# Transformer block with recurrent and attention mixing, then a gated feed-forward network

A Trainium2 kernel in Tile, and a series of changes to it. Each change is traced through the code, then its result is given.

The kernel runs one block over 512 tokens of width 1024: normalisation, a gated recurrent branch beside 16-head attention, an output projection, and a gated feed-forward with a final norm. Each fp32 operand of `mm3` is split into a high and a low part, and `mm3` adds three matmuls into PSUM. Weight chunks listed in `chunks` are mostly loaded by DMA into "raw" tiles and split into "whl" tiles; `prefetch`, running ahead, makes them in list order, and `weights` hands them out. Several products use block sums of the weights; those for `w_ffn_out` are kept in the DRAM tiles `out_kept`, partly by `out_half` calls that `spare_work` places in the feed-forward unit loop, and are read back by `out_sums`. Tracked dependencies and slot releases order the engines, and `manual_schedule` keeps the named engines in program order.

## The inputs

The reference program's inputs, by name, type and shape:

~~~text
x: float32 [1, 512, 1024]
norm_mix_g: float32 [1, 1024]
w_in: float32 [1, 1024, 7168]
b_merge: float32 [1, 2048]
rel_table: float32 [1, 16, 257]
w_attn_out: float32 [1, 1024, 1024]
conv_w: float32 [1, 4, 1024]
conv_b: float32 [1, 1024]
w_rg_r: float32 [1, 16, 64, 64]
b_rg_r: float32 [1, 1024]
w_rg_i: float32 [1, 16, 64, 64]
b_rg_i: float32 [1, 1024]
rg_lambda: float32 [1, 1024]
w_rnn_out: float32 [1, 1024, 1024]
w_o: float32 [1, 1024, 1024]
norm_ffn_g: float32 [1, 1024]
w_ffn_in: float32 [1, 1024, 5632]
w_ffn_out: float32 [1, 2816, 1024]
final_norm_g: float32 [1024]
~~~

## The kernel

This version passes the check below. Parts that the changes do not touch are left out, as marked.

~~~python
from contextlib import ExitStack
import concourse.bass as bass
import concourse.tile as tile
from concourse import mybir
from concourse._compat import with_exitstack
from concourse.masks import make_identity
F32 = mybir.dt.float32
F32R = mybir.dt.float32r
AF = mybir.ActivationFunctionType
ALU = mybir.AluOpType
PSUM = bass.MemoryType.PSUM
P = 128
D = 1024
S = 512
KT = D // P
NT = S // P
HEADS = 16
HD = 64
DFF = 2816
FT = DFF // P
MAXREL = 128
EPS = 1e-6
NEG = -1e30
GELU_C = 0.7978845608028654
GELU_A = 0.044715
C_Q, C_K, C_V, C_XR, C_GR, C_GA, C_GB = (i * D for i in range(7))
V_CW, V_CB, V_BR, V_BI, V_LAM, V_BM, V_GF = 0, 32, 40, 48, 56, 64, 80
NV = 88
CW = 256
N_PLAIN = 3
PAIR_TILES = 2 * (11 - N_PLAIN) - (4 - (N_PLAIN - 1))
@with_exitstack
def block_kernel(ctx: ExitStack, tc: tile.TileContext, x, norm_mix_g, w_in, b_merge, rel_table,
# ... lines 34 to 37 left out
    def pool_of(name, bufs=1, side="left"):
        return tc.tile_pool(name=name, bufs=bufs, side=side, reuse_waits="tile")
    def opened(name, bufs=1, side="left"):
        st = ExitStack()
        return st, st.enter_context(pool_of(name, bufs, side))
    top = ctx.enter_context(pool_of("top", 1, "right"))
    top.tile([P, 120], F32, name="top_fill")
    cp = ctx.enter_context(pool_of("cp"))
    cp.tile([P, 8], F32, name="cp_fill")
    wp = ctx.enter_context(pool_of("wp", 2))
    tg_ = ctx.enter_context(pool_of("tg", 2))
    xn_stack, xnp = opened("xnT")
# ... lines 50 to 54 left out
    ps = ctx.enter_context(tc.tile_pool(name="ps", bufs=2, space=PSUM))
    dr = ctx.enter_context(tc.tile_pool(name="dr", bufs=1, space=bass.MemoryType.DRAM))
    def f(ap):
        return ap.bitcast(F32)
    def mm_tile(name, tag="mm"):
        return ps.tile([P, S], F32, tag=tag, bufs=4 if tag == "mm" else 2, name=name)
    def mm3(o, sh, sl, mh, ml, start, stop, parts=False):
        pe.matmul(o, sh, mh, start=start, stop=False, skip_group_check=parts)
        pe.matmul(o, sh, ml, start=False, stop=False, skip_group_check=parts)
        pe.matmul(o, sl, mh, start=False, stop=stop, skip_group_check=parts)
    def split(hi, lo, src):
        act.activation(hi, src, AF.Copy)
        dve.tensor_sub(lo, src, f(hi))
    def split_pair(o, src):
        split(o[:, 0], o[:, 1], src)
    def cols(src, col, width=CW):
        return (src, col, width)
    chunks = []
    index = {}
    def plan(name, *parts, rows=0, kts=KT):
        index[name] = len(chunks)
        chunks.append((name, parts, rows, kts))
    for j in range(0, KT, 2):
# ... lines 78 to 82 left out
    def plan_qk(pr):
        plan(f"qk{pr}", cols(w_in, C_Q + pr * P, P), cols(w_in, C_K + pr * P, P))
    v_groups = ((0, 3), (1, 2))
    v_kinds = ("w11", "t1", "t2", "w22", "t3", "w21", "t4")
    plan_qk(0)
    plan_qk(1)
# ... lines 89 to 96 left out
    for j in range(0, KT, 2):
        plan(f"ya{j}", cols(w_attn_out, j * P))
    o_kinds = ("w11", "w21", "t1", "t2", "w22", "t3", "t4")
    for kind in o_kinds:
        plan(f"o_{kind}")
    f_units = [f"f{w}{n}" for n in range(3) for w in "gu"]
    f_first = ("w11", "w21", "t4", "t1", "t2", "w22", "t3")
    for unit in f_units:
        for kind in f_first if unit == f_units[0] else v_kinds:
            plan(f"{unit}_{kind}")
    plain, paired = list(range(N_PLAIN)), list(range(N_PLAIN, FT // 2))
    def plan_out(cc, i):
        plan(f"fo{cc}_{i}", cols(w_ffn_out, cc * S, S), rows=2 * i * P, kts=2)
    def plan_block(kind, i):
        plan(f"{kind}_{i}", rows=2 * i * P)
    for i in range(FT // 2):
        plan_out(0, i)
    for i in plain[:-2]:
        plan_out(1, i)
    for i in paired:
        plan_block("t12", i)
    for kind in ("t3b", "t4"):
        for i in paired:
            plan_block(kind, i)
    for i in plain[-2:]:
        plan_out(1, i)
    made = []
# ... lines 124 to 126 left out
    def load(name, k):
        _, parts, rows, kts = chunks[index[name]]
        wide = sum(width for *_, width in parts)
        n = min(4 * CW // wide, kts - k)
        at = rows + k * P
        raw = out_raw_home(name) if name[:2] == "fo" else wp.tile([P, n, wide], F32, tag="raw", bufs=3, name=f"raw_{name}_{k}")
# ... lines 133 to 138 left out
    barrier = ["o_w11"]
    spare = [None]
    out_count = [0]
    out_room = [None]
    raw_count = [0]
    def out_raw_home(name):
        n = raw_count[0] = raw_count[0] + (out_room[0] is not None)
        pl, bufs = (out_room[0], 2) if n % 5 in (2, 4) else (wp, 3)
        return pl.tile([P, 2, S], F32, tag="raw", bufs=bufs, name=f"raw_{name}")
    def out_home(name):
        n = out_count[0] = out_count[0] + 1
        pl, bufs = (wp, 4) if n % 7 in (1, 2, 3, 4) else (out_room[0], 3)
        return pl.tile([P, 2, 2, S], F32R, tag="whl", bufs=bufs, name=f"whl_{name}")
    lows = []
    def high_first(hi, lo, src):
        act.activation(hi, src, AF.Copy)
        lows.append(lambda: dve.tensor_sub(lo, src, f(hi)))
    def low_parts(n=0):
        while len(lows) > n:
            lows.pop(0)()
    out_kept = {i: dr.tile([2, P, D], F32, name=f"out_t{i}") for i in paired}
    out_raw, t4_raw = [], {}
    to_keep = list(paired)
    def out_blocks(tiles, i, at=every):
        for n, raw in enumerate(tiles):
            rows = (2 * i + n) * P
            sp.dma_start(out=raw, in_=w_ffn_out[rows:rows + P, :].rearrange("p (c n) -> p c n", c=2)[:, :, at])
        out_raw.append((tiles, i, at))
# ... lines 167 to 175 left out
    def out_half():
        if out_raw:
            out_sums_kept()
        elif halves_left or to_keep:
            if not halves_left:
                i = to_keep.pop(0)
                halves_left.extend((i, slice(lo, lo + CW)) for lo in (0, CW))
            i, at = halves_left.pop(0)
            tiles = [tg_.tile([P, 2, CW], F32, tag="tg", name=f"half_out{i}_{at.start}_{n}")[:] for n in range(2)]
            out_blocks(tiles, i, at)
    def out_sums(name, rows):
        kind, i = name.split("_")
        i = int(i)
        if kind == "t4":
            hl = spare[0].tile([P, 2, S], F32R, tag="act", bufs=13, name=f"whl_{name}")
        else:
            hl = out_home(name)
        if kind == "t4":
            if i not in t4_raw:
                raw = out_raw_home(name)
                for n, i_ in enumerate(paired[i - paired[0]:][:2]):
                    sp.dma_start(out=raw[:, n], in_=out_kept[i_][1, :, 0:S])
                    t4_raw[i_] = raw[:, n]
            raw = t4_raw[i]
        else:
            raw = out_raw_home(name)
# ... lines 202 to 214 left out
    def v_raw(kind, kh, half, u):
        raw = wp.tile([P, 2, S], F32, tag="raw", bufs=3, name=f"raw_v_{kind}_{kh}{half}{u}")
# ... lines 217 to 221 left out
    def v_weight_sums(u):
        b11, b12, b22 = v_raw("t", 0, 0, u), v_raw("t", 0, 1, u), v_raw("t", 1, 1, u)
        t1, t2 = (aw.tile([P, 2, S], F32, tag="v", bufs=4, name=f"v_t{n}_{u}")[:] for n in (1, 2))
        dve.tensor_sub(t1, b12, b11)
        dve.tensor_sub(t2, b22, t1)
        v_t1.append(t1)
        v_t2.append(t2)
    def v_weights(kind):
        hl = [wp.tile([P, 2, 2, S], F32R, tag="whl", bufs=4, name=f"whl_v_{kind}_{u}") for u in range(2)]
        for u in range(2):
            if kind == "t1":
                src = v_t1[u]
            elif kind in ("t2", "t4"):
                src = v_t2[u]
            elif kind == "t3":
                src = v_raw(kind, 0, 0, u)
                tc.keep_in_program_order(dve.tensor_sub(src, v_t2[u], src))
            else:
                src = v_raw(kind, int(kind[1]) - 1, int(kind[2]) - 1, u)
                if kind == "w21":
                    dve.tensor_sub(v_t2[u], src, v_t2[u])
            split(hl[u][:, 0], hl[u][:, 1], src)
        return lambda part, k: hl[k // 2][:, part, k % 2]
    kept_sums = {(w, n): dr.tile([2, P, D], F32, name=f"{w}_t{n}") for w, n in (("o", 1), ("o", 2), ("f", 1), ("f", 2), ("f", 3))}
    kept_parts = {(w, n): dr.tile([2, P, 2 * D], F32, name=f"{w}_hl{n}") for w, n in (("o", 3), ("o", 4), ("f", 4))}
    def kept_block(dst, w, kh, half, u):
        at = kh * S + u * CW
        sp.dma_start(out=dst, in_={"o": w_o, "f": w_ffn_in}[w][at:at + CW, half * S:half * S + S].rearrange("(k p) e -> p k e", p=P))
    def sums_kept(pl, w, u):
        tiles = [pl.tile([P, 2, S], F32R, tag=f"b{n}", name=f"{w}_b{n}_{u}")[:] for n in range(4)]
# ... lines 252 to 261 left out
        for n, hi, lo in ((3, tiles[1], tiles[0]), (4, tiles[3], tiles[2])):
            if (w, n) not in kept_parts:
                continue
            act.activation(hi, f(lo), AF.Copy)
# ... lines 266 to 269 left out
    def kept_weights(w, kind):
        if (w, kind) == ("f", "t4"):
            hl = [[sums_room.tile([P, 2, S], F32R, tag=f"t{1 + u}{part}", bufs=1, name=f"whl_f_t4_{u}{part}") for part in range(2)]
# ... lines 273 to 278 left out
            return lambda part, k: hl[k // 2][part][:, k % 2]
        pl, bufs = (o_room[0], 2) if w == "o" and kind in ("w11", "t2", "t4") else (wp, 4)
        hl = [pl.tile([P, 2, 2, S], F32R, tag="whl", bufs=bufs, name=f"whl_{w}_{kind}_{u}") for u in range(2)]
        for u in range(2):
            if kind[0] == "t" and (w, int(kind[1])) in kept_parts:
                sp.dma_start(out=f(hl[u][:]).rearrange("p a k e -> p (a k e)"), in_=kept_parts[w, int(kind[1])][u])
                continue
            raw = wp.tile([P, 2, S], F32, tag="raw", bufs=3, name=f"raw_{w}_{kind}_{u}")
# ... lines 287 to 293 left out
    def f_side(unit):
        return S if unit[2] != "2" else (DFF - 4 * S) // 2
    def f_raw(unit, kind, kh, side, u):
# ... lines 297 to 299 left out
        raw = pl.tile([P, 2, S], F32, tag="raw", bufs=bufs, name=f"raw_{unit}_{kind}_{kh}{side}{u}")
# ... lines 301 to 303 left out
    def f_sum(unit, n, u, a, b):
        t = f_sums[n, u] = sums_room.tile([P, 2, S], F32, tag=f"t{n}{u}", bufs=1, name=f"t{n}_{unit}_{u}")[:, :, 0:f_side(unit)]
        return dve.tensor_sub(t, a, b)
    def f_weights(unit, kind):
        hl = [wp.tile([P, 2, 2, S], F32R, tag="whl", bufs=4, name=f"whl_{unit}_{kind}_{u}")[:, :, :, 0:f_side(unit)]
# ... lines 309 to 332 left out
    def prefetch(n):
        while len(made) < min(n, len(chunks), index.get(barrier[0], len(chunks))):
# ... lines 335 to 350 left out
            for k in range(0, kts, step):
                n_ = min(step, kts - k)
                if name in extra:
                    hl = extra[name].tile([P, 2, n_, wide], F32R, tag="whl", bufs=4, name=f"whl_{name}_{k}")
                elif name[:2] == "fo":
                    hl = out_home(name)
                else:
                    hl = wp.tile([P, 2, n_, wide], F32R, tag="whl", bufs=4, name=f"whl_{name}_{k}")
# ... lines 359 to 364 left out
            made.append(lambda part, k, at, tiles=tiles, step=step: tiles[k // step][:, part, k % step, at])
    def weights(name, ahead=1):
        prefetch(index[name] + 1 + ahead)
        if index[name] + 1 == len(made):
            low_parts()
        return made[index[name]]
    def project(o, whl, c, xs, lo=0, hi=S):
        n = len(xs)
        for k in range(n):
            at = slice(c * P, (c + 1) * P)
            mm3(o[:, lo:hi], whl(0, k, at), whl(1, k, at),
                xs[k][:, 0, lo:hi], xs[k][:, 1, lo:hi], k == 0, k == n - 1)
    xt = [nm.tile([P, D], F32, name=f"x{t}") for t in range(NT)]
    for t in range(2):
        sp.dma_start(out=xt[t][:], in_=x[t * P:(t + 1) * P, :])
    idle = tg_.tile([P, S], mybir.dt.bfloat16, tag="tg", name="idle")
    dve.memset(idle[:], 0.0)
    busy = ps.tile([P, S], F32, tag="mm", bufs=4, name="busy")
    for _ in range(16):
        pe.matmul(busy[:], idle[:, 0:P], idle[:], start=True, stop=True)
    gm_r = nm.tile([8, P], F32, name="gm_r")
    act.dma_start(out=gm_r[:], in_=norm_mix_g.rearrange("(t p) -> t p", p=P))
    ident = cp.tile([P, P], F32, name="ident")
    make_identity(nc, ident[:])
    eps_t = cp.tile([P, 1], F32, name="eps_t")
    dve.memset(eps_t[:], EPS)
    warm = cp.tile([P, 1], F32, name="warm")
# ... lines 392 to 397 left out
    wrg_raw = nm.tile([P, 8, 2, 64], F32, name="wrg_raw")
# ... lines 399 to 402 left out
    vr = nm.tile([NV, P], F32, name="vr")
# ... lines 404 to 410 left out
    tab = nm.tile([HEADS, 2 * MAXREL + 1], F32, name="tab")
    act.dma_start(out=tab[:], in_=rel_table)
    def rstd(ssq, name):
        sd = cp.tile([P, 1], F32, tag="sd", bufs=4, name=f"sd_{name}")
        act.activation(sd[:], ssq, AF.Sqrt, bias=eps_t[:], scale=1.0 / D)
        rs = cp.tile([P, 1], F32, tag="rs", bufs=4, name=f"rs_{name}")
        dve.reciprocal(rs[:], sd[:])
        return rs
    def norm_half(pl, src, ssq, g, dst, half, name, whole_of, then=None, between=None, order=(0, 2, 4, 6), banks=None):
        xs = []
        for i in range(2):
            t = 2 * half + i
            rs = rstd(ssq[t], f"{name}{t}")
            xsc = pl.tile([P, D], F32, tag="xs", bufs=2, name=f"xs_{name}{t}")
# ... lines 425 to 428 left out
        for jp in order:
            if between:
                between(jp)
            pts = (banks(jp) if banks else
                   [ps.tile([P, 256], F32, tag=tag, bufs=2, name=f"pt_{name}{half}_{jp + j}") for j, tag in enumerate("ts")])
# ... lines 434 to 446 left out
    def features(pl, tag, name):
        t = pl.tile([P, KT, 2, S], F32R, tag=tag, name=name)
        return t, [t[:, k] for k in range(KT)]
    gm_p = ps.tile([P, S], F32, tag="s", bufs=2, name="gm_p")
    pe.transpose(gm_p[:, 0:8], gm_r[:], ident[0:8, 0:8])
    gm = cp.tile([P, 8], F32, name="gm")
    xn_all, xnT = features(xnp, "xn", "xnT")
    vc = cp.tile([P, NV], F32, name="vc")
    hb = cp.tile([P, 32], F32, name="hb")
    gf = vc[:, V_GF:V_GF + 8]
    def vectors():
        vp = ps.tile([P, S], F32, tag="t", bufs=2, name="vp")
        pe.transpose(vp[:, 0:NV], vr[:], ident[0:NV, 0:NV])
        dve.tensor_copy(vc[:], vp[:, 0:NV])
        pool.tensor_scalar(hb[:, 0:16], vc[:, V_BR:V_BR + 16], 0.5, None, ALU.mult)
        pool.tensor_scalar(hb[:, 16:32], vc[:, V_BM:V_BM + 16], 0.5, None, ALU.mult)
    def softplus_neg():
        lam = vc[:, V_LAM:V_LAM + 8]
        al = cp.tile([P, 8], F32, name="sp_al")
        act.activation(al[:], lam, AF.Abs)
        e = cp.tile([P, 8], F32, name="sp_e")
        act.activation(e[:], al[:], AF.Exp, scale=-1.0)
        e2 = cp.tile([P, 8], F32, name="sp_e2")
        dve.tensor_scalar(e2[:], e[:], 2.0, None, ALU.add)
        r = cp.tile([P, 8], F32, name="sp_r")
        dve.reciprocal(r[:], e2[:])
        s = cp.tile([P, 8], F32, name="sp_s")
        pool.tensor_mul(s[:], e[:], r[:])
        s2 = cp.tile([P, 8], F32, name="sp_s2")
        pool.tensor_mul(s2[:], s[:], s[:])
        poly = cp.tile([P, 8], F32, name="sp_p")
# ... lines 478 to 484 left out
        neg = cp.tile([P, 8], F32, name="sp_n")
# ... lines 486 to 488 left out
        sp2 = cp.tile([P, 8], F32, name="sp2")
        pool.tensor_scalar(sp2[:], neg[:], 2.0, None, ALU.mult)
        sp4 = cp.tile([P, 8], F32, name="spm4")
# ... lines 492 to 494 left out
    def junk_of(pl, tag, bufs, name):
        return pl.tile([P, D], F32, tag=tag, bufs=bufs, name=f"junk_{name}")
    def rstds(half):
        q = cp.tile([P, 4], F32, tag="ssq", bufs=4, name=f"ssq{half}")
        sd = cp.tile([P, 2], F32, tag="sd", bufs=4, name=f"sd_mix{half}")
        rs = cp.tile([P, 2], F32, tag="rs", bufs=4, name=f"rs_mix{half}")
# ... lines 501 to 511 left out
        return sd, rs
    def scaled_rows(half, i, xs, rs, at, eng=None):
        dst, src = xs[i][:, at], xt[2 * half + i][:, at]
        if eng is act:
            act.activation(dst, src, AF.Copy, scale=rs[:, i:i + 1])
        else:
            dve.tensor_scalar(dst, src, rs[:, i:i + 1], None, ALU.mult)
    def scaled_first(half):
        xs = [nm.tile([P, D], F32, tag="xs", bufs=2, name=f"xs_mix{2 * half + i}") for i in range(2)]
# ... lines 521 to 525 left out
    def scaled_rest(half, xs, rs):
        scaled_rows(half, 0, xs, rs, high)
        scaled_rows(half, 1, xs, rs, high, act)
    def turned(half, xs, jp):
        pts = [ps.tile([P, 256], F32, tag=tag, bufs=2, name=f"pt_mix{half}_{jp}{tag}") for tag in "ts"]
# ... lines 531 to 538 left out
    def part_of(k, part, half):
        return xnT[k][:, part, half * 256:half * 256 + 256]
    def chunk_in_parts(name):
        tiles = [wp.tile([P, 2, 4, CW], F32R, tag="whl", bufs=4, name=f"whl_{name}_{k}") for k in (0, 4)]
# ... lines 543 to 564 left out
    wrg = rw2.tile([P, 2, 8, P], F32R, bufs=1, name="wrg")
    def gate_weights():
        raw = wrg_raw[:].rearrange("p t a e -> p t (a e)")
        act.activation(wrg[:, 0], raw, AF.Copy)
        pool.tensor_sub(wrg[:, 1], raw, f(wrg[:, 0]))
# ... lines 570 to 600 left out
    ext = nm.tile([HEADS, 640], F32, tag="junk", bufs=1, name="ext")
    ext_d = dr.tile([HEADS, 640], F32, name="ext_d")
# ... lines 603 to 605 left out
    def bias_tile(h):
        b = aw.tile([P, S], F32, tag="bias", bufs=2, name=f"bias{h}")
# ... lines 608 to 616 left out
    def conv_in(j, po_xr):
        xc = rw.tile([P, S], F32, tag="xc", name=f"xc{j}")
        tap = vc[:, V_CW + 24 + j:V_CW + 25 + j]
        act.activation(xc[:], po_xr[:], AF.Identity, bias=vc[:, V_CB + j:V_CB + j + 1], scale=tap)
        return xc
    def conv_taps(j, po_xr, xc):
        for d in range(1, 4):
            at = V_CW + 8 * (3 - d) + j
            dve.scalar_tensor_tensor(xc[:, d:S], po_xr[:, 0:S - d], vc[:, at:at + 1], xc[:, d:S], ALU.mult, ALU.add)
    def conv_out(j, xc):
        xch = rw2.tile([P, 2, S], F32R, tag="xch", name=f"xch{j}")
        act.activation(xch[:, 0], xc[:], AF.Copy)
        pool.tensor_sub(xch[:, 1], xc[:], f(xch[:, 0]))
        return xch
    def rnn_conv(j, po_xr):
        xc = conv_in(j, po_xr)
        conv_taps(j, po_xr, xc)
        return xc, conv_out(j, xc)
    def gelu_in(j, po_gr):
        g = rw.tile([P, S], F32, tag="g", name=f"g{j}")
        act.activation(g[:], po_gr[:], AF.Square, scale=(GELU_C * GELU_A) ** 0.5)
        dve.scalar_tensor_tensor(g[:], g[:], GELU_C, po_gr[:], ALU.add, ALU.mult)
        return g
    def gelu_out(g, po_gr):
        act.activation(g[:], g[:], AF.Tanh)
        dve.scalar_tensor_tensor(g[:], g[:], 1.0, po_gr[:], ALU.add, ALU.mult)
    def rnn_gelu(j, po_gr):
        g = gelu_in(j, po_gr)
        gelu_out(g, po_gr)
        return g
    def rnn_gate_products(j, xch, tag):
        pos = [ps.tile([P, S], F32, tag=tag, bufs=4 if tag == "mm" else 2, name=f"rg{j}_{n}") for n in range(2)]
# ... lines 649 to 654 left out
    def rnn_gates(j, xc, pos, g):
        gates = []
        for n in range(2):
            gt = rw.tile([P, S], F32, tag=f"gt{n}", bufs=(2, 3)[n], name=f"gt{j}_{n}")
# ... lines 659 to 664 left out
        if j % 2 == 0:
            u_pairs.append(rw.tile([P, 2, S], F32, tag="u", bufs=2, name=f"u{j}"))
# ... lines 667 to 670 left out
        a = rw.tile([P, S], F32, tag="a", bufs=3, name=f"a{j}")
# ... lines 672 to 675 left out
    def rnn_scan(j, u, a, ti, g):
# ... lines 677 to 679 left out
        if j % 2 == 0:
            rnn_pairs.append(rnp.tile([P, 2, 2, S], F32R, tag="big", bufs=4, name=f"rnn{j}"))
# ... lines 682 to 705 left out
    def z_tiles(w, js):
        for j in js:
            late = w == "a" and j >= 4
            t = zp.tile([P, 2, S], F32, tag="late" if late else f"z{w}{j}", bufs=2 if late else 1, name=f"z{w}{j}")
            for c in range(2):
                (ta if w == "a" else zB)[j + c] = t[:, c]
# ... lines 712 to 714 left out
    def gate(w, j):
        po = tile_of(f"g{'ab'[w]}{j - j % 2}", j % 2, "t" if j < 2 and w == 0 else "mm")
        act.activation((ta, zB)[w][j], po[:], AF.Tanh, bias=hb[:, 16 + 8 * w + j:17 + 8 * w + j], scale=0.5)
# ... lines 718 to 734 left out
    for j in range(0, KT, 2):
# ... lines 736 to 749 left out
        if j in (0, 2):
            for tags in (("b0", "b1"), ("b2", "b3"))[j > 0:]:
                out_blocks([f(obp.tile([P, 2, S], F32R, tag=tag, name=f"{tag}_out{j}")[:]) for tag in tags], to_keep.pop(0))
# ... lines 753 to 755 left out
    def blocks(ap):
        return ap.rearrange("p (b i) -> p b i", i=P)
    def backwards(ap):
        return blocks(ap)[:, :, ::-1]
    def halves(e):
        own, other = slice(e * HD, e * HD + HD), slice(HD - e * HD, 2 * HD - e * HD)
        return own, other
    qk = {}
    def qk_pool(pr):
        return aw if pr % 2 else qkp
    def q_tile(pr):
        po = mm_tile(f"po_q{pr}")
        project(po, weights(f"qk{pr}"), 0, xnT)
        q = qk_pool(pr).tile([P, 2, S], F32R, tag="qk", bufs=3, name=f"q{pr}")
# ... lines 770 to 775 left out
    def k_tile(pr):
        po = mm_tile(f"po_k{pr}")
        project(po, weights(f"qk{pr}"), 1, xnT)
        kh = qk_pool(pr).tile([P, 2, S], F32R, tag="qk", bufs=3, name=f"kh{pr}")
        kl = qk_pool(pr).tile([P, 2, S], F32R, tag="qk", bufs=3, name=f"kl{pr}")
# ... lines 781 to 796 left out
    def x_block(half, kh, part):
        return xn_all[:, 4 * kh:4 * kh + 4, part, half * 256:half * 256 + 256]
    def x_sums():
        s, s3 = (zp.tile([P, 4, 256], F32, tag="late", bufs=2, name=f"v_s{n}")[:] for n in (1, 3))
        out = {}
        def parted(key, src):
            pl, tag = (aw, "v") if key == "s4" else (aw2, "pt")
            hi, lo = (pl.tile([P, 4, 256], F32R, tag=tag, bufs=4, name=f"v_{key}{n}") for n in "hl")
            split(hi[:], lo[:], src)
            out[key] = hi, lo
        def chain(dst, first_, *rest):
            (op, one, two) = first_
            tc.keep_in_program_order(op(dst, one, two))
            for op, one in rest:
                op(dst, dst, one)
# ... lines 812 to 819 left out
    def v_pairs(gr, half):
        if gr in v_groups[0]:
            o = aw.tile([P, 2, S], F32R, tag="v", bufs=4, name=f"v{gr}_{half}")[:]
        elif gr == v_groups[1][0]:
            o = v_big[0][:, half]
        else:
            o = zp.tile([P, 2, S], F32R, tag="late", bufs=2, name=f"v{gr}_{half}")[:]
# ... lines 827 to 829 left out
    def v_all(sums):
# ... lines 831 to 842 left out
        def keep(o, banks):
            for a in range(2):
                act.activation(o[:, a], banks[a][:], AF.Copy)
        def given(half, side, src):
            for a in range(2):
                for n, gr in enumerate(v_groups[side]):
                    v = vs[gr][2 * half + a]
                    split(v[:, :, 0::3], v[:, :, 1:3], src(a)[:, n * CW:(n + 1) * CW].rearrange("p (a b d) -> p a b d", a=2, b=2))
# ... lines 851 to 857 left out
        keeps = [rnp.tile([P, 2, 2, S], F32, tag="big", bufs=4, name=f"v_keep{n}") for n in range(2)]
        v_big.append(rnp.tile([P, 2, 2, S], F32R, tag="big", bufs=4, name="v_big"))
# ... lines 860 to 877 left out
    def scores(h):
# ... lines 879 to 881 left out
        lsum = cp.tile([P, NT], F32, tag="lsum", bufs=2, name=f"l{h}")
        nmax = cp.tile([P, NT], F32, tag="nmax", bufs=2, name=f"m{h}")
        rl = cp.tile([P, NT], F32, tag="rl", bufs=2, name=f"rl{h}")
        prob = [aw2.tile([P, (qb + 1) * P], F32, tag=f"p{qb}", name=f"p{h}_{qb}") for qb in range(NT)]
        low = ps.tile([P, S], F32, tag="s", bufs=2, name=f"s{h}_01")
        scs = [low[:, 0:P], low[:, 256:512], mm_tile(f"s{h}_2"), ps.tile([P, S], F32, tag="s", bufs=2, name=f"s{h}_3")]
# ... lines 888 to 905 left out
    def transposed(h, prob):
        pp = [aw2.tile([P, 2, S], F32R, tag="pt", bufs=4, name=f"pp{h}_{i}") for i in range(3)]
        for i, kbs in enumerate(((0,), (1,), (2, 3))):
            pt = mm_tile(f"pT{h}_{i}") if i == 2 else ps.tile([P, S], F32, tag="t", bufs=2, name=f"pT{h}_{i}")
# ... lines 910 to 919 left out
    def weigh(h, pp):
        pr, e = divmod(h, 2)
        own, other = halves(e)
        if e == 0:
            oacc.append(tg_.tile([P, S], F32, tag="tg", name=f"oacc{pr}"))
# ... lines 925 to 933 left out
        if e == 1:
            if pr % 2 == 0:
                aT_pairs.append(rnp.tile([P, 2, 2, S], F32R, tag="big", bufs=4, name=f"aT{pr}"))
# ... lines 937 to 939 left out
    def fill(h):
        if h >= 12:
            if h % 2 == 0:
                z_tiles("a", (h - 8,))
            return gate(0, h - 8)
        (k_tile if h % 2 else q_tile)(2 + h // 2)
# ... lines 946 to 957 left out
    with tc.manual_schedule(engines={mybir.EngineType.PE}):
        v_all(sums)
        for h in range(HEADS):
# ... lines 961 to 967 left out
            if h + 1 in (1,):
                out_blocks([wp.tile([P, 2, S], F32, tag="raw", bufs=3, name=f"raw_out{h}_{n}")[:] for n in range(2)], to_keep.pop(0))
# ... lines 970 to 978 left out
    for j in range(KT):
# ... lines 980 to 985 left out
        if j < 4:
            s3 = tg_.tile([P, 256], F32, tag="tg", name=f"ms3_{j}")
# ... lines 988 to 1002 left out
    ht = [hp.tile([P, D], F32, name=f"h{t}") for t in range(NT)]
# ... lines 1004 to 1006 left out
    bl = {(kh, half): hnp.tile([P, 2, 4, 256], F32R, name=f"hn{kh}{half}") for kh, half in ((0, 0), (1, 0), (1, 1))}
    x32 = [x32p.tile([P, 2, S], F32, name=f"x32_{i}") for i in range(4)]
    def f_at(k, half):
        return x32[k // 2][:, k % 2, half * 256:half * 256 + 256]
    def hn_at(k, part, half):
        return bl[k // 4, half][:, part, k % 4] if (k // 4, half) in bl else None
# ... lines 1013 to 1015 left out
    q2 = [cp.tile([P, 2], F32, name=f"hsq2_{t}") for t in range(NT)]
# ... lines 1017 to 1024 left out
    def o_add(banks, half, cc, last=False):
        for a in range(2):
# ... lines 1027 to 1031 left out
            if last:
                junk = tg_.tile([P, S], F32, tag="tg", name=f"hj{t}_{cc}")
                act.activation(junk[:], hs, AF.Square, accum_out=q2[t][:, cc:cc + 1])
    def o_rows(half):
        for a in range(2):
            t = 2 * half + a
            q = cp.tile([P, 1], F32, tag="ssq", bufs=4, name=f"hsq{t}")
# ... lines 1039 to 1042 left out
    def o_last_rows(jp):
        if jp == 4:
            o_product(ox, "t4", "x22", False)
            o_add(ox, 1, 0, True)
            o_rows(1)
# ... lines 1048 to 1071 left out
    def act_tile(i):
        if i not in act2:
            act2[i] = acp.tile([P, 2, S], F32, tag="act", name=f"act{i}")
        return act2[i]
    bt = {n: btp.tile([P, 2, 4, 256], F32R, name=f"bt{n}") for n in ("s1", "s2", "s3", "s4")}
    f_rows = {"w11": (0, 0), "w21": (1, 0), "t4": (1, 1), "t1": "s1", "t2": "s2", "w22": "s4", "t3": "s3"}
    def f_product(banks, unit, kind, start, ahead=1, of=(0, 1), ks=range(4)):
        w = weights(f"{unit}_{kind}", ahead)
        rows = f_rows[kind]
        src = bt[rows] if isinstance(rows, str) else bl[rows]
        for a in of:
            at = slice(a * P, (a + 1) * P)
            for k in ks:
                mm3(banks[a], src[:, 0, k, at], src[:, 1, k, at], w(0, k), w(1, k), start and k == 0, k == 3, parts=True)
    def f_banks(unit, name, tag="mm"):
        return [mm_tile(f"{unit}_{name}{a}", tag)[:, 0:f_side(unit)] for a in range(2)]
    def f_keep(pl, unit, name, **kw):
        t = pl.tile([P, 2, S], F32, name=f"keep_{unit}_{name}", **kw)
        return [t[:, a, 0:f_side(unit)] for a in range(2)]
    def kept(o, banks):
        for a in range(2):
            act.activation(o[a], banks[a], AF.Copy)
    def gated(unit, half, side, banks, keep=None):
        for a in range(2):
            o = sg[2 * half + a, side]
            if unit[1] == "g":
                if keep:
                    dve.tensor_add(o, banks[a], keep[a])
                ins = act.activation(o, o if keep else banks[a], AF.Silu)
                if unit == f_units[0] and half == side == a == 0:
                    tc.keep_in_program_order(ins)
            else:
                if keep:
                    dve.tensor_add(keep[a], banks[a], keep[a])
                (pool if keep and (unit != f_units[-1] or side) else dve).tensor_mul(o, o, keep[a] if keep else banks[a])
    def turns_of(n, sg):
        def turn(side, i):
            j = 8 * n + side * (f_side(f"fg{n}") // P) + i
            pt = mm_tile(f"pt_act{j}", "t" if n == 2 and i == 2 else "s")
            for t in range(NT):
                pe.transpose(pt[:, t * P:(t + 1) * P], sg[t, side][:, i * P:(i + 1) * P], ident[:])
            act.activation(act_tile(j // 2)[:, j % 2], pt[:], AF.Copy)
        return [lambda side=side, i=i: turn(side, i) for side in (1, 0) for i in range(f_side(f"fg{n}") // P)]
    turns = []
    def turn(n=2):
        for _ in range(min(n, len(turns))):
            turns.pop(0)()
    sg = {}
    for t in range(NT):
        o = acp.tile([P, 2, S], F32, tag="act", name=f"sg0_{t}")
# ... lines 1122 to 1125 left out
    def first_products(jp):
        n = (4, 6, 0, 2).index(jp)
        if n:
            f_product(fy, "fg0", "w21", True, of=((n - 1) // 2,), ks=((0, 1), (2, 3))[(n - 1) % 2])
    def turned_in(jp):
        return fz if jp in (6, 2) else [mm_tile(f"pt_ffn1_{jp + j}", "s") for j in range(2)]
    f_product(fx, "fg0", "w11", True)
    kept(x1, fx)
    norm_half(x32p, ht, hsq, gf, hn_at, 1, "ffn", f_at, None, first_products, (4, 6, 0, 2), turned_in)
    f_product(fy, "fg0", "w21", True, of=(1,), ks=(2, 3))
    gated("fg0", 0, 0, fy, x1)
    def of_x(kh, half, i):
        return x32[2 * kh + i][:, :, half * 256:half * 256 + 256]
    ss = {n: acp.tile([P, 4, 256], F32, tag="act", name=f"sum_{n}") for n in ("s1", "s2", "s3", "s4")}
    def own_half(n, i):
        return ss[n][:, 2 * i:2 * i + 2]
    def x_sum(n, op, in0, in1):
        for i in range(2):
            ins = op(own_half(n, i), in0(i), in1(i))
            if i == 0 and n != "s1":
                tc.keep_in_program_order(ins)
            split(bt[n][:, 0, 2 * i:2 * i + 2], bt[n][:, 1, 2 * i:2 * i + 2], own_half(n, i))
    x_sum("s1", dve.tensor_add, lambda i: of_x(0, 1, i), lambda i: of_x(1, 1, i))
    f_product(fz, "fg0", "t4", True)
    kept(y4, fz)
    x_sum("s2", dve.tensor_sub, lambda i: own_half("s1", i), lambda i: of_x(0, 0, i))
# ... lines 1152 to 1156 left out
    fz = f_banks("fg0", "t", "t")
    f_product(fz, "fg0", "t1", True)
    kept(z1, fz)
    f_product(fx, "fg0", "t2", False)
    kept(x2, fx)
    f_product(fz, "fg0", "w22", False)
    gated("fg0", 0, 1, fz, x2)
    f_product(fx, "fg0", "t3", False)
# ... lines 1165 to 1167 left out
    def split_act(i):
        o = act2[i]
        if i == 0:
            hi = acp.tile([P, 2, S], F32R, tag="act", bufs=13, name=f"act_hi{i}")
        else:
            hi = sums_room.tile([P, 2, S], F32R, tag=("t10", "t11", "t20", "t21")[i - 1], bufs=1, name=f"act_hi{i}")
        lo = acp.tile([P, 2, S], F32R, tag="act", bufs=13, name=f"act_lo{i}")
        act.activation(hi[:], o[:], AF.Copy)
        (dve if i > 2 else pool).tensor_sub(lo[:], o[:], f(hi[:]))
        for c in range(2):
            actT[2 * i + c] = (hi[:, c], lo[:, c])
    def spare_work(kind):
        if unit in f_units[1:5] and kind in ("w11", "t1", "w22", "t4"):
            out_half()
    for unit in f_units[1:]:
        n, last = int(unit[2]), unit == f_units[-1]
        if unit[1] == "g":
            sg = {(t, side): sc.tile([P, S], F32, tag="sg", bufs=8, name=f"sg{n}_{t}{side}")[:, 0:f_side(unit)]
# ... lines 1186 to 1194 left out
        x1, x2, z1 = (f_keep(sc, unit, n_, tag="keep", bufs=3) for n_ in ("x1", "x2", "z1"))
        f_product(fx, unit, "w11", True)
        kept(x1, fx)
        spare_work("w11")
        turn()
        f_product(fz, unit, "t1", True)
        kept(z1, fz)
        spare_work("t1")
        turn()
        f_product(fx, unit, "t2", False)
        kept(x2, fx)
        spare_work("t2")
        turn()
        if last:
            split_act(0)
        f_product(fz, unit, "w22", False)
        gated(unit, 0, 1, fz, x2)
        spare_work("w22")
# ... lines 1213 to 1217 left out
        fy = f_banks(unit, "y", "t")
        f_product(fy, unit, "w21", True)
        gated(unit, 0, 0, fy, x1)
        spare_work("w21")
        f_product(fx, unit, "t4", False, 2 if last else 1)
        gated(unit, 1, 0, fx)
        spare_work("t4")
# ... lines 1225 to 1228 left out
    osq = [cp.tile([P, 4], F32, name=f"osq{t}") for t in range(NT)]
# ... lines 1230 to 1232 left out
    def pair_tile(i, name):
        if spare_tags:
            return sums_room.tile([P, 2, 2, 256], F32R, tag=spare_tags.pop(), bufs=1, name=f"{name}{i}")
        return ohp[0].tile([P, 2, 2, 256], F32R, tag="act", bufs=PAIR_TILES, name=f"{name}{i}")
    def a_first(i):
        o, left[i] = act2[i], pair_tile(i, "left")
        split(left[i][:, :, 0], left[i][:, :, 1], o[:, :, 0:256])
    def a_sums(i):
        o, right_[i] = act2[i], pair_tile(i, "right")
        s = tg_.tile([P, 2, 256], F32, tag="tg", name=f"s_{i}")
        a11, a12, a21, a22 = (o[:, c, t * 256:t * 256 + 256] for t in range(2) for c in range(2))
        dve.tensor_add(s[:, 1], a21, a22)
        dve.tensor_sub(s[:, 0], s[:, 1], a11)
        dve.tensor_sub(a11, a11, a21)
        dve.tensor_sub(a12, a12, s[:, 0])
        split(right_[i][:, :, 0], right_[i][:, :, 1], s[:])
    def a_second(i):
        split(left[i][:, :, 0], left[i][:, :, 1], act2[i][:, :, 0:256])
    def a_last(i):
        split(right_[i][:, 0, 0], right_[i][:, 0, 1], act2[i][:, 1, 256:])
    def out_pair(o, t, i, w, start=False, at=every):
        for c in range(2):
            toks = slice(t * P, (t + 1) * P)
            mm3(o, actT[2 * i + c][0][:, toks], actT[2 * i + c][1][:, toks], w(0, c, at), w(1, c, at),
                start and c == 0, False, parts=True)
    def out_block(o, lhs, which, a, w, k, start, at=every):
        toks = slice(a * P, (a + 1) * P)
        mm3(o, lhs[:, which, 0, toks], lhs[:, which, 1, toks], w(0, k, at), w(1, k, at), start, False, parts=True)
    def h_add(cc, t, po, at=every):
        hs = ht[t][:, cc * S + at.start:cc * S + at.stop]
        dve.tensor_add(hs, po, hs)
    def h_sum(cc, t, po, i, at=every):
        hs = ht[t][:, cc * S + at.start:cc * S + at.stop]
        dve.tensor_add(hs, po, hs)
        junk = tg_.tile([P, S], F32, tag="tg", name=f"oj{t}_{i}")
        act.activation(junk[:, at], hs, AF.Square, accum_out=osq[t][:, i:i + 1])
    scaled = {}
    def h_scale(cc, t, at=every):
        if t not in scaled:
            scaled[t] = ohp[0].tile([P, D], F32, tag="act", bufs=PAIR_TILES, name=f"hg{t}")
        n = slice(cc * S + at.start, cc * S + at.stop)
        dve.tensor_mul(scaled[t][:, n], ht[t][:, n], g_fin[:, n])
    parts = {}
    def out_norm(t, i):
        part = cp.tile([P, 1], F32, tag="part", bufs=5, name=f"part{t}_{i}")
        dve.tensor_scalar(part[:], osq[t][:, i:i + 1], 1.0 / D, parts[t][:, 0:1] if i else EPS, ALU.mult, ALU.add)
        parts[t] = part
    def h_norm(t, i):
        o = scaled[t]
        sd = cp.tile([P, 1], F32, tag="sd", bufs=4, name=f"osd{t}")
        act.activation(sd[:], osq[t][:, i:i + 1], AF.Sqrt, bias=parts[t][:], scale=1.0 / D)
        rs = cp.tile([P, 1], F32, tag="rs", bufs=4, name=f"ors{t}")
        dve.reciprocal(rs[:], sd[:])
        act.activation(o[:, 0:384], o[:, 0:384], AF.Copy, scale=rs[:, 0:1])
        dve.tensor_scalar(o[:, 384:], o[:, 384:], rs[:, 0:1], None, ALU.mult)
        sp.dma_start(out=out[t * P:(t + 1) * P, 384:], in_=o[:, 384:])
        act.dma_start(out=out[t * P:(t + 1) * P, 0:384], in_=o[:, 0:384])
    def bank(tag, name):
        return ps.tile([P, S], F32, tag=tag, bufs=4 if tag == "mm" else 2, name=name)
    def spread(todo, n):
        for _ in range(min(n, len(todo))):
            todo.pop(0)()
    with tc.manual_schedule(engines={mybir.EngineType.PE, mybir.EngineType.DVE, mybir.EngineType.Activation}):
        po = [bank("mm", f"po_out0_{t}") for t in range(NT)]
        firsts = [lambda i=i: a_first(i) for i in paired]
        sums = [lambda i=i: a_sums(i) for i in paired]
        for i in plain:
            w = weights(f"fo0_{i}", 3 + (i == plain[-1]))
            for t in range(NT):
                out_pair(po[t][:], t, i, w, i == 0)
            if i + 2 in plain:
                split_act(i + 2)
            if i == 0:
# ... lines 1306 to 1309 left out
                ohp.append(ctx.enter_context(pool_of("act_hi", 1, "right")))
                out_room[0] = ctx.enter_context(pool_of("out", 1, "right"))
                barrier[0] = None
            else:
                spread(firsts, 1)
                spread(sums, 1)
                spread(firsts, 1)
        pq = [bank("s", f"p_out{a}") for a in range(2)]
        last_pairs = paired[-3:]
        def two_sided(one, two, then=None):
            held_ = []
            for n, i in enumerate(paired):
                one(n, i)
                if i in last_pairs:
                    held_.append(lambda n=n, i=i: two(n, i))
                else:
                    two(n, i)
                if then:
                    then(n)
            for what in held_:
                what()
        pw = {}
        def p_one(n, i):
            pw[i] = weights(f"fo0_{i}", 4 if n < 4 else 2)
            if n == 0:
                for t in (2, 3):
                    h_add(0, t, po[t][:])
            for a in range(2):
                out_block(pq[a][:], left[i], 0, a, pw[i], 0, n == 0)
            if i == paired[-1]:
                for a in range(2):
                    h_add(0, a, pq[a][:])
        def p_two(n, i):
            for a in range(2):
                out_block(po[a][:], left[i], 1, a, pw[i], 1, False)
        def p_then(n):
            spread(firsts, 1)
            if n in (1, 3, 5):
                spread(sums, 1)
        two_sided(p_one, p_two, p_then)
        for a in range(2):
            h_sum(0, a, po[a][:], 0)
        po = [bank("mm", f"po_out1_{t}") for t in range(NT)]
        ws = [weights(f"fo1_{i}", 2) for i in plain[:-2]]
        for ts in ((2, 3), (0, 1)):
            for i, w in zip(plain[:-2], ws):
                for t in ts:
                    out_pair(po[t][:], t, i, w, i == 0)
        todo = [lambda i=i: a_second(i) for i in paired]
        qq = [bank("t", f"q_out{a}") for a in range(2)]
        def t_one(n, i):
            spread(sums, 1)
            pw[i] = weights(f"t12_{i}", 4)
            for a in range(2):
                out_block(pq[a][:], right_[i], 0, a, pw[i], 1, False)
            if i == paired[-1]:
                for a in range(2):
                    h_add(1, a, pq[a][:])
        def t_two(n, i):
            for a in range(2):
                out_block(qq[a][:], right_[i], 1, a, pw[i], 0, n == 0)
        two_sided(t_one, t_two, lambda n: spread(todo, n > 0))
        for a in range(2):
            h_add(1, 2 + a, qq[a][:])
        spread(todo, len(todo))
        weights(f"t3b_{paired[-1]}", 0)
        if plain[:-2]:
            h_add(1, 3, po[3][:, CW:S], slice(CW, S))
        for i in paired:
            a_last(i)
        weights(f"t4_{paired[3]}", 0)
        g_fin = acp.tile([P, D], F32, tag="act", bufs=13, name="g_fin")
        pool.dma_start(out=g_fin[:], in_=final_norm_g.partition_broadcast(P))
        ws = [weights(f"t3b_{i}", 0) for i in paired]
        pairs_ = list(zip(ws, paired))
        for some in (pairs_[:-6], pairs_[-6:]):
            for w, i in some:
                for a in range(2):
                    out_block(pq[a][:], left[i], 0, a, w, 0, False)
            if some is not pairs_ and len(some) == 6:
                for a in range(2):
                    h_add(1, 2 + a, pq[a][:])
                weights(f"t4_{paired[-1]}", 0)
            for w, i in some:
                for a in range(2):
                    out_block(qq[a][:], left[i], 1, a, w, 1, False)
        for a in range(2):
            h_scale(0, a)
            out_norm(a, 0)
        wl = [weights(f"fo1_{i}", 0) for i in plain[-2:]]
        for a in range(2):
            for i in paired:
                out_block(pq[a][:], right_[i], 0, a, weights(f"t4_{i}", 0), 0, False)
            h_add(1, a, qq[a][:])
            if a:
                h_sum(0, 2, pq[0][:], 0)
        h_scale(0, 2)
    with tc.manual_schedule(engines={mybir.EngineType.PE, mybir.EngineType.DVE}):
        pieces = [*((t, every) for t in range(3)), (3, slice(0, CW)), (3, slice(CW, S))]
        last = bank("t", "po_last")
        for n, (t, at) in enumerate(pieces):
            o = po[t][:, at] if n < 4 else last[:, 0:CW]
            for i, w in zip(plain[-2:], wl):
                out_pair(o, t, i, w, (n == 4 or not plain[:-2]) and i == plain[-2], at)
            if n == 0:
                h_sum(0, 3, pq[1][:], 0)
# ... lines 1416 to 1425 left out
_INS = ["x", "norm_mix_g", "w_in", "b_merge", "rel_table", "w_attn_out", "conv_w", "conv_b", "w_rg_r", "b_rg_r",
        "w_rg_i", "b_rg_i", "rg_lambda", "w_rnn_out", "w_o", "norm_ffn_g", "w_ffn_in", "w_ffn_out", "final_norm_g"]
def kernel(**inputs):
# ... lines 1429 to 1433 left out
    for name in _INS:
# ... lines 1435 to 1438 left out
        args.append(nc.dram_tensor(f"in_{name}_dram", a.shape, mybir.dt.from_np(a.dtype), kind="ExternalInput").ap())
    args.append(nc.dram_tensor("out_0_dram", (S, D), F32, kind="ExternalOutput").ap())
    with tile.TileContext(nc, schedule_with_timeline_sim=True) as tc:
        block_kernel(tc, *args)
    r = _run(nc, [arrays], core_ids=[0])
    return r.results[0]["out_0_dram"].reshape(1, S, D)
~~~

## The check

Each version is built for the chip and then run in the instruction-level simulator with its race detector on. The run must end, and the outputs must be finite and agree with the reference within bounds. A version can fail by a data race (a PSUM bank conflict among them), a semaphore race, a deadlock, NaN or inf, wrong values, a read of memory that it has not written, or a refusal by the build. The simulator fills memory that was never written with NaN and refuses most reads of bytes that still belong to an earlier tile. Tile gives a tile its slot at its first write; tiles of one tag take their slots in the order in which the code first writes them, while other ready work may be reordered; a deadlock over slots is found when the kernel is built.

## Change 1, to the kernel above

This one passes the check and is taken as given; later changes start from it.

~~~diff
--- before.py
+++ after.py
@@ -129,7 +129,7 @@
         wide = sum(width for *_, width in parts)
         n = min(4 * CW // wide, kts - k)
         at = rows + k * P
-        raw = out_raw_home(name) if name[:2] == "fo" else wp.tile([P, n, wide], F32, tag="raw", bufs=3, name=f"raw_{name}_{k}")
+        raw = wp.tile([P, n, wide], F32, tag="raw", bufs=3, name=f"raw_{name}_{k}")
         to = 0
         for src, col, width in parts:
             sp.dma_start(out=raw[:, :, to:to + width],
@@ -140,11 +140,6 @@
     spare = [None]
     out_count = [0]
     out_room = [None]
-    raw_count = [0]
-    def out_raw_home(name):
-        n = raw_count[0] = raw_count[0] + (out_room[0] is not None)
-        pl, bufs = (out_room[0], 2) if n % 5 in (2, 4) else (wp, 3)
-        return pl.tile([P, 2, S], F32, tag="raw", bufs=bufs, name=f"raw_{name}")
     def out_home(name):
         n = out_count[0] = out_count[0] + 1
         pl, bufs = (wp, 4) if n % 7 in (1, 2, 3, 4) else (out_room[0], 3)
@@ -192,13 +187,13 @@
             hl = out_home(name)
         if kind == "t4":
             if i not in t4_raw:
-                raw = out_raw_home(name)
+                raw = wp.tile([P, 2, S], F32, tag="raw", bufs=3, name=f"raw_{name}")
                 for n, i_ in enumerate(paired[i - paired[0]:][:2]):
                     sp.dma_start(out=raw[:, n], in_=out_kept[i_][1, :, 0:S])
                     t4_raw[i_] = raw[:, n]
             raw = t4_raw[i]
         else:
-            raw = out_raw_home(name)
+            raw = wp.tile([P, 2, S], F32, tag="raw", bufs=3, name=f"raw_{name}")
         if kind == "t12":
             sp.dma_start(out=raw[:], in_=out_kept[i][:, :, S:].rearrange("c p n -> p c n"))
         elif kind == "t3b":
@@ -1177,7 +1172,7 @@
         for c in range(2):
             actT[2 * i + c] = (hi[:, c], lo[:, c])
     def spare_work(kind):
-        if unit in f_units[1:5] and kind in ("w11", "t1", "w22", "t4"):
+        if unit in f_units[1:5] and kind in ("w11", "t2", "w22", "w21"):
             out_half()
     for unit in f_units[1:]:
         n, last = int(unit[2]), unit == f_units[-1]
@@ -1297,7 +1292,7 @@
         firsts = [lambda i=i: a_first(i) for i in paired]
         sums = [lambda i=i: a_sums(i) for i in paired]
         for i in plain:
-            w = weights(f"fo0_{i}", 3 + (i == plain[-1]))
+            w = weights(f"fo0_{i}", 3)
             for t in range(NT):
                 out_pair(po[t][:], t, i, w, i == 0)
             if i + 2 in plain:
@@ -1311,8 +1306,9 @@
                 out_room[0] = ctx.enter_context(pool_of("out", 1, "right"))
                 barrier[0] = None
             else:
-                spread(firsts, 1)
-                spread(sums, 1)
+                for _ in range(2):
+                    spread(firsts, 1)
+                    spread(sums, 1)
                 spread(firsts, 1)
         pq = [bank("s", f"p_out{a}") for a in range(2)]
         last_pairs = paired[-3:]
@@ -1344,7 +1340,7 @@
                 out_block(po[a][:], left[i], 1, a, pw[i], 1, False)
         def p_then(n):
             spread(firsts, 1)
-            if n in (1, 3, 5):
+            if n in (1, 3):
                 spread(sums, 1)
         two_sided(p_one, p_two, p_then)
         for a in range(2):
@@ -1404,7 +1400,6 @@
             if a:
                 h_sum(0, 2, pq[0][:], 0)
         h_scale(0, 2)
-    with tc.manual_schedule(engines={mybir.EngineType.PE, mybir.EngineType.DVE}):
         pieces = [*((t, every) for t in range(3)), (3, slice(0, CW)), (3, slice(CW, S))]
         last = bank("t", "po_last")
         for n, (t, at) in enumerate(pieces):
~~~

## Change 2, on top of change 1

~~~diff
--- before.py
+++ after.py
@@ -1172,7 +1172,7 @@
         for c in range(2):
             actT[2 * i + c] = (hi[:, c], lo[:, c])
     def spare_work(kind):
-        if unit in f_units[1:5] and kind in ("w11", "t2", "w22", "w21"):
+        if unit in f_units[1:5] and kind in ("w11", "t1", "w21", "t4"):
             out_half()
     for unit in f_units[1:]:
         n, last = int(unit[2]), unit == f_units[-1]
@@ -1194,7 +1194,6 @@
         turn()
         f_product(fz, unit, "t1", True)
         kept(z1, fz)
-        spare_work("t1")
         turn()
         f_product(fx, unit, "t2", False)
         kept(x2, fx)
~~~

This change makes spare_work act at w11, t1, w21 and t4, and deletes the call spare_work("t1") from the unit loop. Two things are to be checked: whether the out_half calls still reached empty to_keep, halves_left and out_raw so that out_sums reads only written parts of out_kept, and whether each half_out pair in tg is consumed by out_sums_kept before its slots are needed again.

`to_keep = list(paired)` holds the indices 3 to 10. `to_keep.pop(0)` runs three times under `if j in (0, 2):` and once under `if h + 1 in (1,):`, which leaves 7, 8, 9 and 10 to `out_half`. Each has two halves, and each half takes one call that loads and one that reaches `out_sums_kept()`, so 16 calls are needed. `f_units[1:5]` admits four units. Of the kinds w11, t1, w21 and t4, the call for t1 is gone, so three per unit make 12 calls.

Twelve calls cover six halves, those of 7, 8 and 9. Index 10 stays in `to_keep`, no `out_blocks` receives it, and `out_kept[10]` is never written. Chunk t12_10 then reads `out_kept[i][:, :, S:]` from it.

A pair fills the two slots of `tg_`, and `out_half` loads another only when `out_raw` is empty, so that place holds. The t12_10 weights come from unwritten memory, which is NaN in the simulator.

Verdict: it produces NaN or inf.

Result: the version produced NaN or inf.

~~~text
NonfiniteError: out_t10_99 has 131072 nan elements, 100%
~~~

## Change 3, on top of change 1

~~~diff
--- before.py
+++ after.py
@@ -1172,7 +1172,7 @@
         for c in range(2):
             actT[2 * i + c] = (hi[:, c], lo[:, c])
     def spare_work(kind):
-        if unit in f_units[1:5] and kind in ("w11", "t2", "w22", "w21"):
+        if unit in f_units[1:5] and kind in ("w11", "t1", "w21", "t4"):
             out_half()
     for unit in f_units[1:]:
         n, last = int(unit[2]), unit == f_units[-1]
@@ -1213,10 +1213,8 @@
         fy = f_banks(unit, "y", "t")
         f_product(fy, unit, "w21", True)
         gated(unit, 0, 0, fy, x1)
-        spare_work("w21")
         f_product(fx, unit, "t4", False, 2 if last else 1)
         gated(unit, 1, 0, fx)
-        spare_work("t4")
         if unit[1] == "u":
             turns += turns_of(n, sg)
     turn(3)
@@ -1287,7 +1285,7 @@
     def spread(todo, n):
         for _ in range(min(n, len(todo))):
             todo.pop(0)()
-    with tc.manual_schedule(engines={mybir.EngineType.PE, mybir.EngineType.DVE, mybir.EngineType.Activation}):
+    with tc.manual_schedule(engines={mybir.EngineType.PE, mybir.EngineType.DVE}):
         po = [bank("mm", f"po_out0_{t}") for t in range(NT)]
         firsts = [lambda i=i: a_first(i) for i in paired]
         sums = [lambda i=i: a_sums(i) for i in paired]
~~~

This change makes spare_work act at w11, t1, w21 and t4, deletes its w21 and t4 calls, and drops Activation from the output section's manual_schedule. Two things are to be checked: whether the remaining out_half calls write every part of out_kept that out_sums reads, and whether Activation work, free to be reordered there, still obtains its whl and act slots without a cycle against in-order PE and DVE.

Four of the eight indices in `to_keep` are popped before the unit loop: three under `if j in (0, 2):` and one under `if h + 1 in (1,):`. Indices 7 to 10 remain, with two halves each and two `out_half` calls per half, 16 in all. The new tuple admits w11, t1, w21 and t4, but the calls for w21 and t4 are deleted, and those for t2 and w22 no longer match. Two calls in each of four units make 8.

Eight calls cover four halves, those of 7 and 8. `to_keep` still holds 9 and 10, so `out_kept[9]` and `out_kept[10]` have no writer. The t12 chunks are planned in index order, so t12_9 is the first to read `out_kept[i][:, :, S:]` from unwritten memory.

Dropping Activation only removes ordering edges. Tiles of one tag, whl or act, are still first written in code order, and the version it starts from had no circle with those edges present. The slots hold, but the sums for 9 and 10 do not exist.

Verdict: it produces NaN or inf.

Result: the version produced NaN or inf.

~~~text
NonfiniteError: out_t9_98 has 131072 nan elements, 100%
~~~

## Change 4, on top of change 1

~~~diff
--- before.py
+++ after.py
@@ -1172,7 +1172,7 @@
         for c in range(2):
             actT[2 * i + c] = (hi[:, c], lo[:, c])
     def spare_work(kind):
-        if unit in f_units[1:5] and kind in ("w11", "t2", "w22", "w21"):
+        if unit in f_units[1:5] and kind in ("w11", "t1", "w22", "t4"):
             out_half()
     for unit in f_units[1:]:
         n, last = int(unit[2]), unit == f_units[-1]
~~~

This change moves two of the four spare_work positions per unit, so out_half runs after w11, t1, w22 and t4. Two things are to be checked: whether the out_half calls reached over f_units[1:5] still load and sum every remaining half of out_kept, and whether each half_out pair in tg is released by out_sums_kept before the next pair needs the two slots.

Before the unit loop, `to_keep.pop(0)` runs three times under `if j in (0, 2):` and once under `if h + 1 in (1,):`, so indices 7 to 10 remain. At two halves each and a load and a sum per half, they take 16 `out_half` calls. The loop contains calls for w11, t1, w22 and t4, and all four match the new tuple; four units in `f_units[1:5]` give 16, the count of the version it starts from. `out_half` takes no argument and branches only on `out_raw`, `halves_left` and `to_keep`, so the same count leaves the same state. The last call stands in fg2; seven fu2 chunks and twelve fo chunks still separate it from t12_3, so every write of `out_kept` precedes its read in the code.

`tg_` has 2 slots and one pair fills both. The branch that loads is reached only when `out_raw` is empty, so w11 loads, t1 sums, w22 loads and t4 sums. Each new pair waits on readers that stand earlier in the code.

Verdict: it passes the check.

Result: the version passed the check.

## Change 5, on top of change 1

~~~diff
--- before.py
+++ after.py
@@ -1172,7 +1172,7 @@
         for c in range(2):
             actT[2 * i + c] = (hi[:, c], lo[:, c])
     def spare_work(kind):
-        if unit in f_units[1:5] and kind in ("w11", "t2", "w22", "w21"):
+        if unit in f_units[1:5] and kind in ("w11", "t1", "w21", "t4"):
             out_half()
     for unit in f_units[1:]:
         n, last = int(unit[2]), unit == f_units[-1]
@@ -1198,13 +1198,11 @@
         turn()
         f_product(fx, unit, "t2", False)
         kept(x2, fx)
-        spare_work("t2")
         turn()
         if last:
             split_act(0)
         f_product(fz, unit, "w22", False)
         gated(unit, 0, 1, fz, x2)
-        spare_work("w22")
         turn()
         if last:
             split_act(1)
~~~

This change makes spare_work act at w11, t1, w21 and t4, and deletes its calls at t2 and w22. Two things are to be checked: whether the calls left in the unit loop run out_half often enough to write every part of out_kept that out_sums reads, and whether each half_out load in tg is followed by its out_sums_kept before the next load takes those slots.

The tuple becomes w11, t1, w21 and t4, and the deleted calls are those for t2 and w22, which the new tuple would reject anyway. The four matching calls all stand in the loop, and `f_units[1:5]` is fu0, fg1, fu1 and fg2, so `out_half` runs 16 times. The need is also 16: three pops under `if j in (0, 2):` and one under `if h + 1 in (1,):` leave indices 7 to 10, with two halves each and two calls per half. The version it starts from makes 16 calls too, and `out_half` depends only on its lists, so they end in the same state. All this precedes fu2, while the t12 chunks are planned after every fu2 and fo0 chunk.

A half_out pair occupies both slots of `tg_`. `if out_raw:` comes first in `out_half`, so a pair still pending is sent to `out_sums_kept()` before another can be loaded. Per unit, w11 and w21 load while t1 and t4 sum, and the next load finds its releasing readers earlier in the code.

Verdict: it passes the check.

Result: the version passed the check.
